# A change to a kernel

A Trainium2 kernel in raw Bass. Each change is traced through the code before it is run; then its result is given, and at the end why.

## The inputs

From the reference program:

~~~python
D_MODEL = 1024
BATCH = 1
SEQ = 128
DEPTH = 1
DEC_BATCH = 1
DEC_SEQ = 1024
PAST_LEN = 256
GRID_W = 64
N_RET_HEADS = 4
RET_DK = 256
RET_DV = 256
D_RET = N_RET_HEADS * RET_DV
D_QK = N_RET_HEADS * RET_DK
D_CONV = 1024
CONV_WIDTH = 31
D_FF = 2816
FFN_CONV_WIDTH = 3
CHUNK = 128
ROPE_BASE = 10000.0
EPS = 1e-6
GN_EPS = 1e-5
IN_COLS = 2 * D_QK + 2 * D_RET + 2 * D_CONV + 2 * D_MODEL
kernel_name = 'retention_conformer_convffn_dit_step'
_drawn_inputs = setup_inputs
def setup_inputs(seed: int = 0) -> dict:
    key = jax.random.key(seed)
    ks = jax.random.split(key, 32)
    def nrm(k, shape, scale):
        return jax.random.normal(k, shape, jnp.float32) * scale
    gamma = 1.0 - 2.0 ** (-5.0 - np.arange(N_RET_HEADS))
    base_logit = jnp.asarray(np.log(gamma) - np.log1p(-gamma), dtype=jnp.float32)
    st_shape = (DEC_BATCH, DEPTH, N_RET_HEADS, RET_DK, RET_DV)
    return {
        'x_prompt': nrm(ks[0], (BATCH, SEQ, D_MODEL), 1.0),
        'x_sample': nrm(ks[1], (DEC_BATCH, DEC_SEQ, D_MODEL), 1.0),
        'state_ret_fwd': nrm(ks[2], st_shape, 0.5),
        'state_ret_bwd': nrm(ks[3], st_shape, 0.5),
        'c': nrm(ks[4], (DEC_BATCH, D_MODEL), 1.0),
        'c_ctx': nrm(ks[5], (D_MODEL,), 1.0),
        'norm1_pre': 1.0 + nrm(ks[6], (DEPTH, D_MODEL), 0.1),
        'norm1_post': 1.0 + nrm(ks[7], (DEPTH, D_MODEL), 0.1),
        'norm2_pre': 1.0 + nrm(ks[8], (DEPTH, D_MODEL), 0.1),
        'norm2_post': 1.0 + nrm(ks[9], (DEPTH, D_MODEL), 0.1),
        'ada_w': nrm(ks[10], (DEPTH, D_MODEL, 6 * D_MODEL), D_MODEL ** -0.5),
        'ada_b': nrm(ks[11], (DEPTH, 6 * D_MODEL), 0.02),
        'w_in': nrm(ks[12], (DEPTH, D_MODEL, IN_COLS), D_MODEL ** -0.5),
        'ret_decay_fwd': base_logit[None] + nrm(ks[13], (DEPTH, N_RET_HEADS), 0.1),
        'ret_decay_bwd': base_logit[None] + nrm(ks[14], (DEPTH, N_RET_HEADS), 0.1),
        'ret_gn_w': 1.0 + nrm(ks[15], (DEPTH, D_RET), 0.1),
        'ret_w_out': nrm(ks[16], (DEPTH, D_RET, D_MODEL), D_RET ** -0.5),
        'conv_dw_w': nrm(ks[17], (DEPTH, CONV_WIDTH, D_CONV), CONV_WIDTH ** -0.5),
        'conv_dw_b': nrm(ks[18], (DEPTH, D_CONV), 0.02),
        'conv_ln_w': 1.0 + nrm(ks[19], (DEPTH, D_CONV), 0.1),
        'conv_ln_b': nrm(ks[20], (DEPTH, D_CONV), 0.02),
        'conv_w_out': nrm(ks[21], (DEPTH, D_CONV, D_MODEL), D_CONV ** -0.5),
        'w_mix_out': nrm(ks[22], (DEPTH, D_MODEL, D_MODEL), D_MODEL ** -0.5),
        'ffn_w_up': nrm(ks[23], (DEPTH, D_MODEL, 2 * D_FF), D_MODEL ** -0.5),
        'ffn_dw_w': nrm(ks[24], (DEPTH, FFN_CONV_WIDTH, 2 * D_FF), FFN_CONV_WIDTH ** -0.5),
        'ffn_dw_b': nrm(ks[25], (DEPTH, 2 * D_FF), 0.02),
        'ffn_w_down': nrm(ks[26], (DEPTH, D_FF, D_MODEL), D_FF ** -0.5),
    }
def setup_inputs(seed=0):
    import zlib
    import numpy as np
    out = dict(_drawn_inputs(seed))
    spreads = {}
    factors = {'state_ret_fwd': 27.526,
     'state_ret_bwd': 31.468,
     'conv_dw_b': 6.225,
     'conv_ln_b': 8.0,
     'ffn_dw_b': 5.188}
    for name, (base, spread) in spreads.items():
        noise = np.random.default_rng([zlib.crc32(name.encode()), seed]).standard_normal(out[name].shape)
        drawn = base * np.exp(spread * noise) if base else spread * noise
        out[name] = __import__('jax').numpy.asarray(drawn.astype(out[name].dtype))
    for name, factor in factors.items():
        out[name] = (out[name] * factor).astype(out[name].dtype)
    return out
~~~

## The kernel

This version passes the check below. Parts that the changes do not touch are left out, as marked.

~~~python
from contextlib import ExitStack
import numpy as np
import concourse.bass as bass
from concourse import mybir
P = 128
D = 1024
KT = D // P
LAT, CTX = 1024, 128
T = LAT + CTX
NT = T // P
NL = LAT // P
TG = 384
NTG = T // TG
TL = 192
NTL = T // TL
HEADS, DK, DV = 4, 256, 256
# ... lines 17 to 19 left out
FKT = FF // P
EPS, GN_EPS = 1e-6, 1e-5
GRID_W = 64
CHW = 1024
# ... lines 24 to 31 left out
AX = mybir.AxisListType
V_C, V_CC, V_N1PRE, V_N2PRE, V_LNW, V_LNB, V_CDB, V_N1POST, V_N2POST, V_ADAB = 0, 8, 16, 24, 32, 40, 48, 56, 64, 72
SH1, SC1, G1, SH2, SC2, G2 = range(6)
def shape_tables():
    nf = DK // 4
    inv = (10000.0 ** (-np.arange(nf, dtype=np.float32) / nf)).astype(np.float32)
    tok = np.arange(LAT)
# ... lines 39 to 47 left out
    scale = DK ** -0.5
    dist = np.stack([np.maximum(rel, 0), np.maximum(-rel, 0), (rel >= 0) * scale, (rel <= 0) * scale], 1)
    table = np.concatenate([pos, dist.reshape(P, 4 * P)], 1).astype(np.float32)
    return rope.reshape(NL, P, 4 * P), np.ascontiguousarray(table)
def build(nc, a, out_xp, out_xs, out_sf, out_sb):
    ctx = ExitStack()
    def sb(name, shape, dt=F32, stack=None):
        return (stack or ctx).enter_context(nc.sbuf_tensor(name, shape, dt))
    def sem(name):
        return ctx.enter_context(nc.semaphore(name))
    with ctx:
# ... lines 59 to 65 stand in the diff
        gain_d = nc.dram_tensor("gain_d", [64, P], F32, kind="Internal").ap()
        w_base = (nc.sbuf_base + 31) // 32 * 32
        W_hi = sb("W_hi", [P, 6, CHW], F32R)
        W_lo = sb("W_lo", [P, 6, CHW], F32R)
        W_raw = sb("W_raw", [P, 3, CHW])
        V0 = sb("V0", [P, P])
        VF = sb("VF", [P, 4 * FKT * 2])
        mod = sb("mod", [P, 48, 2])
        ident = sb("ident", [P, P])
        mean_w = sb("mean_w", [P, P])
        mst = sb("mst", [P, NT, 8])
        arena = (nc.sbuf_base + 31) // 32 * 32
        def at(name, shape, off, dt=F32):
            return nc.alloc_sbuf_tensor_at(name, shape, dt, offset=off)
# ... lines 80 to 105 left out
        gates = sb("gates", [P, 2, T], F32, s_U)
# ... lines 107 to 109 left out
        s_Q = ExitStack()
        gn_row = sb("gn_row", [P, D], F32, s_Q)
        gn_head = sb("gn_head", [P, 256], F32, s_Q)
        qk_st = sb("qk_st", [P, 3, 512], F32, s_Q)
        vg_st = sb("vg_st", [P, 3, 512], F32, s_Q)
        rope_c = sb("rope_c", [P, 512], F32, s_Q)
        rope_s = sb("rope_s", [P, 512], F32, s_Q)
        sb("rope_gap", [P, 2 * U_IN + 2 * T + 2 * U_OUT + 64 - (D + 256 + 6 * 512 + 2 * 512)], F32, s_Q)
# ... lines 118 to 127 stand in the diff
        qkvg = sb("qkvg", [P, NT, 4, 256], F32, s_R)
        S = sb("S", [P, NL, 2, 512], F32, s_R)
# ... lines 130 to 161 left out
        mask = sb("mask", [P, P], F32, s_R)
        mtmp = sb("mtmp", [P, 4, P], F32, s_R)
# ... lines 164 to 205 stand in the diff
            return (W_hi[:, s, :], W_lo[:, s, :]) if s < 6 else (W2_hi[:, s - 6, :], W2_lo[:, s - 6, :])
        def wraw(n, ring):
            s = n % ring
            return W_raw[:, s, :] if s < 3 else W2_raw[:, 0, :]
        def mslot(n):
# ... lines 211 to 214 left out
            return X_hi[:, n - 18, :], X_lo[:, n - 18, :]
# ... lines 216 to 228 left out
        q.dve_own = sem("dve_own")
# ... lines 230 to 240 left out
        q.ada_used = sem("ada_used")
# ... lines 242 to 258 left out
        q.adaU_ok = sem("adaU_ok")
# ... lines 260 to 308 left out
        q.rT_ok = sem("rT_ok")
        q.rT_s0 = sem("rT_s0")
# ... lines 311 to 319 stand in the diff
        q.mt_ev = sem("mt_ev")
        q.m_hi_ok = sem("m_hi_ok")
# ... lines 322 to 354 left out
        conv_st = [q.conv_st0, q.conv_st1]
        gate_st = [q.gate_st0, q.gate_st1]
# ... lines 357 to 360 left out
        cr_in = [sem(f"cr_in{g}") for g in range(NTG)]
# ... lines 362 to 379 left out
        def f_loads(i, role):
            if isinstance(i, int):
                return f_number(i, role) // 3 + 1
# ... lines 383 to 392 stand in the diff
        def T_number(j):
            return j + 1 if j < 2 else 2 * j + 1
# ... lines 395 to 402 left out
        def up_bank(kind, g):
            return (0, 1, 4)[g] if kind == 0 else (2, 3, 5)[g]
        block = ctx.enter_context(nc.Block())
        @block.sync
        def _(sp):
# ... lines 408 to 443 left out
            def q_chunk(h, e):
                g, j = e // 4, e % 4
                sp.wait_ge(q.w_lo, h * 8 + (32 + e - 3))
# ... lines 447 to 475 stand in the diff
                return gain_d[c * KT:(c + 1) * KT, :].rearrange("k p -> (k p)").partition_broadcast(P)
            wr, wc, wx = (a[n][0].rearrange("(k p) n -> p k n", p=P) for n in ("ret_w_out", "conv_w_out", "w_mix_out"))
            def m_chunk(n):
                if n == 0:
                    sp.wait_ge(q.w_lo, 64)
                if n >= 3:
# ... lines 482 to 488 stand in the diff
                    sp.dma_start(dst.rearrange("p (k n) -> p k n", k=2),
                                 wx[:, 2 * j:2 * j + 2, half * 512:(half + 1) * 512]).then_inc(wr_in[n % 3], 16)
# ... lines 491 to 498 left out
            def state_loads(h, first):
                for d, (name, slot) in enumerate((("state_ret_fwd", 0), ("state_ret_bwd", NL - 1))):
# ... lines 501 to 506 left out
            for s_ in qk_st_s + vg_st_s:
                sp.wait_ge(s_, 16 * 3)
# ... lines 509 to 513 left out
            for s_ in qk_st_s + vg_st_s:
                sp.wait_ge(s_, 16 * 3 * HEADS)
# ... lines 516 to 524 left out
            for s_, n in ((rT_s[0], 5), (rT_s[1], 4)):
# ... lines 526 to 547 stand in the diff
                if n < 8:
                    sp.dma_start(part_d[n], part_t[:, n % 2, :]).then_inc(part_st[n % 2], 16)
# ... lines 550 to 556 left out
            def xt_load(t):
# ... lines 558 to 560 left out
                sp.dma_start(xt[:, t % 2, :], x_of(t)).then_inc(xt_in[t % 2], 16)
# ... lines 562 to 571 left out
            def f_chunk(i, role):
# ... lines 573 to 577 left out
                else:
                    p, kind = role // 4, role % 2
                    sp.dma_start(dst.rearrange("p (k n) -> p k n", k=KT),
                                 wu[:, :, bass.ds(i * 256 + (p * P + kind * FF), P)]).then_inc(wr_in[f_raw(i, role)], 16)
# ... lines 582 to 591 left out
            for s_, n in ((xt_st[0], 5), (xt_st[1], 4)):
                sp.wait_ge(s_, 16 * n)
# ... lines 594 to 617 left out
        def _(pe):
            def mm(out, l, r, start, stop):
                return pe.matmul(out, l, r, start=start, stop=stop)
# ... lines 621 to 663 left out
            def u_step(i, e):
# ... lines 665 to 674 left out
                if e == 0 and not isinstance(i, int):
                    pe.wait_ge(q.adaU_ok, i)
# ... lines 677 to 684 left out
            def q_step(h, first):
                for n in range(18):
# ... lines 687 to 693 left out
                    for k in range(KT):
# ... lines 695 to 699 left out
                        mm(o, A_hi[:, t, k, :], wh, k == 0, False)
# ... lines 701 to 716 stand in the diff
            for h in range(1, HEADS):
# ... lines 718 to 727 left out
            def r_head(h, first):
# ... lines 729 to 779 left out
                for j in range(NT):
# ... lines 781 to 807 left out
                    mm(o, sm_hi[:, p, :], v_hi[:, p, :], True, False)
                    mm(o, sm_hi[:, p, :], v_lo[:, p, :], False, False)
                    mm(o, sm_lo[:, p, :], v_hi[:, p, :], False, True).then_inc(q.in_ps, 1)
# ... lines 811 to 814 left out
                turned(HEADS - 1, j)
# ... lines 816 to 830 stand in the diff
                        mm(o, wh[:, k, :], hi[:, k, tok], k == 0, False)
# ... lines 832 to 837 stand in the diff
                pe.wait_ge(q.t_dve, 5 * t + XN2)
# ... lines 839 to 841 left out
                for k in range(KT):
                    last = pe.transpose(ps[:, b0 + k // 4, (k % 4) * P:(k % 4 + 1) * P], mo[:, t % 2, k * P:(k + 1) * P], ident[:, :])
                last.then_inc(q.h2_ps, 1)
            for t in range(NT):
                for half in range(2):
# ... lines 847 to 849 left out
                    for k in range(KT):
# ... lines 851 to 853 left out
                        if half == 0 and t % 3 == 0:
                            pe.wait_ge(q.m_lo_ok, NTG * k + t // 3 + 1)
# ... lines 856 to 862 left out
            def up(i, p, kind, groups=range(NTG), first=False):
# ... lines 864 to 866 left out
                if not first:
                    pe.wait_ge((q.fa_ev, q.fg_ev)[kind], i * 2 + p)
# ... lines 869 to 872 left out
                if NTG - 1 in groups:
                    last.then_inc((q.fa_ps, q.fg_ps)[kind], 1)
            def down(i, first=False):
# ... lines 876 to 878 left out
                for n in range(2 * NT):
# ... lines 880 to 883 left out
                    tok, col = slice(t * P, (t + 1) * P), slice(half * 512, (half + 1) * 512)
# ... lines 885 to 916 left out
        def _(act):
            def copy(dst, src):
                return act.activation(dst, src, ACT.Copy)
# ... lines 920 to 935 left out
            for k in range(KT):
# ... lines 937 to 941 left out
                act.activation(h_[:, 0:LAT].rearrange("p (b n) -> p b n", b=2), ps[:, b:b + 2, :], ACT.Identity,
                               bias=mod[:, SH1 * KT + k, 0:1], scale=hscale[:, k, 0:1])
                act.activation(h_[:, LAT:T], ps[:, b + 2, 0:P], ACT.Identity,
                               bias=mod[:, SH1 * KT + k, 1:2], scale=hscale[:, k, 1:2]).then_inc(q.hT_f, 1)
# ... lines 946 to 997 left out
            act.wait_ge(q.ada_used, 48)
            for s_ in gate_st:
                act.wait_ge(s_, 16 * KT)
# ... lines 1001 to 1008 left out
            for s_ in conv_st:
                act.wait_ge(s_, 16 * KT)
# ... lines 1011 to 1015 left out
            def q_step(h, first, last):
# ... lines 1017 to 1028 left out
                for t in range(NT):
# ... lines 1030 to 1034 left out
                    src = ps[:, (9 + t) % 6, :]
                    copy(vg_st[:, t % 3, 0:256], src[:, 0:256])
# ... lines 1037 to 1062 stand in the diff
            act.wait_ge(q.dk_arg, 7)
            act.activation(dk_c[:, :, :], dk_a[:, :, :], ACT.Exp).then_inc(q.dk_exp, 1)
            act.wait_ge(q.gain_t, 1)
            copy(gmr[:, :], ps[0:64, 7, 0:P]).then_inc(q.gain_c, 1)
            for h in range(1, HEADS):
                q_step(h, False, h == HEADS - 1)
            def split_m(n):
                if n < 3:
                    act.wait_ge(q.q_ps, 18 * HEADS)
                elif n < 16:
                    act.wait_ge(q.mt_ps, NTG * (n - 2))
                else:
                    act.wait_ge(q.mt_ps, NTG * (14 if n == 16 else 15 if n == 17 else 16))
                act.wait_ge(wr_in[n % 3], 16 * (n // 3 + 1))
                copy(mslot(n)[0], wraw(n, 3)).then_inc(q.w_hi, 1)
            def r_head(h, first):
                for c in range(NT):
# ... lines 1080 to 1083 left out
                    copy(k_hi[:, s, :], qkvg[:, c, 1, :]).then_inc(q.kv_hi, 1)
                    act.wait_ge(q.vs_ok, h * NT + c + 1)
                    copy(vs_hi[:, s, :], vs[:, s, :]).then_inc(q.kv_hi, 1)
# ... lines 1087 to 1092 left out
                    if c == 6:
# ... lines 1094 to 1096 left out
                        for d in range(2):
                            ins = act.activation(mtmp[:, d, :], tab[:, NPOS + d * P:NPOS + (d + 1) * P], ACT.Exp,
                                                 scale=hd[:, 6 + d:7 + d])
                        ins.then_inc(q.mexp, 1)
                state_evac(h, NL - 1, first)
                if first:
                    for s_ in qk_st_s + vg_st_s:
                        act.wait_ge(s_, 16 * 3 * HEADS)
# ... lines 1105 to 1150 left out
            def state_evac(h, c, first):
# ... lines 1152 to 1161 left out
                else:
                    if not first:
                        act.wait_ge(q.st_f_st, h * 32)
                    copy(st_out[:, :, :, :], ps[:, b:b + 2, :].rearrange("p d (k e) -> p d k e", k=2)).then_inc(q.P_evac, 1)
# ... lines 1166 to 1169 left out
            def norm_root(h, j):
                p = j % 2
                act.wait_ge(q.gn_v, h * NT + (j + 1))
                act.activation(gstd[:, p, 1:2], gstd[:, p, 0:1], ACT.Sqrt).then_inc(q.gn_q, 1)
            def rT_out(h, j, first):
# ... lines 1175 to 1179 left out
                copy(rT_st[:, p, :, :].rearrange("p k n -> p (k n)"), ps[:, turned_bank(j), 0:256]).then_inc(q.rT_ok, 1)
# ... lines 1181 to 1196 left out
            def hi_part(g, raw, hi, which):
                act.wait_ge(cr_in[g], 16 * (which + 1))
                tok = slice(g * TG, (g + 1) * TG)
                for k in range(KT):
                    copy(hi[:, k, tok], raw[:, k, tok]).then_inc(q.cr_hi_ok, 1)
            def m_part(e):
                n, g = e // NTG - 8, e % NTG
                act.wait_ge(q.mt_ev, e + 1)
                t = slice(3 * g, 3 * g + 3)
                copy(m_hi[:, t, n, :], m_raw[:, t, n, :]).then_inc(q.m_hi_ok, 1)
            def split_f(i, role, used=None):
                if used is not None:
                    act.wait_ge(*used)
# ... lines 1210 to 1217 stand in the diff
                elif n == 14:
# ... lines 1219 to 1229 stand in the diff
                act.wait_ge(q.mo_ps, 2 * t + 2)
                if t:
                    act.wait_ge(q.t_act, 4 * (t - 1) + SQ_2)
                b0, b1 = mix_banks(t)
                act.activation(sq_junk[:, :].rearrange("p (b n) -> p b n", b=2), ps[:, b0:b1, :], ACT.Square,
                               accum_out=mst[:, t, 0:1]).then_inc(q.t_act, 1)
            def square_2(t):
                act.wait_ge(q.t_dve, 5 * t + X2)
                act.dma_start(x2_d[t], xt[:, t % 2, :]).then_inc(xt_st[t % 2], 16)
                act.wait_ge(q.t_act, 4 * t + SQ_1)
                act.activation(sq_junk[:, :], xt[:, t % 2, :], ACT.Square, accum_out=mst[:, t, 4:5]).then_inc(q.t_act, 1)
            def root(t, which):
                act.wait_ge(q.t_dve, 5 * t + (VAR_1, VAR_2)[which])
                c = 4 * which
                act.activation(mst[:, t, c + 2:c + 3], mst[:, t, c + 1:c + 2], ACT.Sqrt).then_inc(q.t_act, 1)
            def B_part(t):
                act.wait_ge(q.h2_ps, t + 1)
                b0, b1 = turn_banks(t)
                copy(B_hi[:, t, :, :].rearrange("p (b k) n -> p b (k n)", b=2), ps[:, b0:b1, :]).then_inc(q.B_hi_ok, 1)
            act.wait_ge(q.mt_ev, 16 * NTG)
# ... lines 1250 to 1263 left out
            def f_step(i, p, first=False):
                for kind in range(2):
                    ev, c0, cv = ((q.fa_ev, q.fa_c0, q.fa_c), (q.fg_ev, q.fg_c0, q.fg_c))[kind]
                    act.wait_ge((q.fa_ps, q.fg_ps)[kind], i * 2 + p + 1)
# ... lines 1268 to 1272 left out
                    copy(f_in[:, kind, 2 + LAT:2 + T], ps[:, b2, LAT - 2 * TG:TG]).then_inc(ev, 1)
                    act.wait_ge(ev, i * 2 + p + 1)
                    if not first:
                        act.wait_ge((q.gact_lo, q.fprod)[kind], i * 2 + p)
                    act.activation(f_cv[:, kind, :], f_in[:, kind, 1:1 + F_OUT], ACT.Identity,
                                   bias=VF[:, bass.ds(i * 2 + (6 * FKT + kind * FKT + p), 1)],
                                   scale=VF[:, bass.ds(i * 2 + (2 * FKT + kind * FKT + p), 1)]).then_inc(c0, 1)
# ... lines 1280 to 1472 left out
        def _(dve):
            steps = [0]
            def then(ins):
                steps[0] += 1
                ins.then_inc(q.dve_own, 1)
                dve.wait_ge(q.dve_own, steps[0])
# ... lines 1479 to 1541 left out
            def q_step(h, first):
                for t in range(NT):
# ... lines 1544 to 1548 left out
                    if t < NL:
# ... lines 1550 to 1555 left out
                        for a_ in range(2):
                            for s_ in range(2):
                                ins = dve.tensor_tensor(parts(rope_s[:, :])[:, s_, :, a_, :], parts(src)[:, s_, :, 1 - a_, :],
# ... lines 1559 to 1563 left out
                        dve.tensor_tensor(dst, rope_c[:, :], rope_s[:, :], ALU.add).then_inc(q.rope_ok, 1)
# ... lines 1565 to 1581 left out
            for m in (13, 11, 9, 7, 5, 3):
                then(dve.scalar_tensor_tensor(out=p_, in0=p_, scalar=1.0 / m, in1=zz, op0=ALU.add, op1=ALU.mult))
            then(dve.scalar_tensor_tensor(out=p_, in0=p_, scalar=1.0, in1=z_, op0=ALU.add, op1=ALU.mult))
            then(dve.tensor_scalar(p_, p_, 2.0, None, ALU.mult))
            then(dve.scalar_tensor_tensor(out=lg[:, :], in0=dec[:, :], scalar=0.0, in1=p_, op0=ALU.min, op1=ALU.subtract))
# ... lines 1587 to 1592 left out
            dve.wait_ge(q.dk_exp, 2)
# ... lines 1594 to 1621 stand in the diff
                if c == 0:
# ... lines 1623 to 1628 left out
                dve.scalar_tensor_tensor(out=S[:, c + 1, :, 0:256], in0=S[:, c, :, 0:256], scalar=hd[:, 4:5],
                                         in1=ps[:, 2 * (c % 2), :].rearrange("p (k e) -> p k e", k=2), op0=ALU.mult, op1=ALU.add).then_inc(q.Sscan, 1)
            def finish(h, j, first=False):
                p = j % 2
                dve.wait_ge(q.gn_q, h * NT + (j + 1))
                dve.reciprocal(gstd[:, p, 2:3], gstd[:, p, 1:2]).then_inc(q.gn_r, 1)
# ... lines 1635 to 1637 left out
                dve.tensor_scalar(o_y[:, p, :], o_o[:, p, :], bn2[:, p, 0:1], gstd[:, p, 2:3], ALU.subtract, ALU.mult).then_inc(q.y_ok, 1)
            def r_head(h, first):
# ... lines 1640 to 1643 left out
                for c in range(NT):
# ... lines 1645 to 1654 left out
                    if c == 8:
                        dve.wait_ge(q.mexp, h + 1)
                        for d in range(2):
                            ins = dve.tensor_tensor(mtmp[:, 2 + d, :], mtmp[:, d, :], tab[:, NPOS + (2 + d) * P:NPOS + (3 + d) * P], ALU.mult)
                        ins.then_inc(q.mask_ok, 1)
                        dve.wait_ge(q.mask_ok, h * 2 + 1)
                        dve.tensor_tensor(mask[:, :], mtmp[:, 2, :], mtmp[:, 3, :], ALU.add).then_inc(q.mask_ok, 1)
                if first:
                    for s_ in qk_st_s + vg_st_s:
                        dve.wait_ge(s_, 16 * 3 * HEADS)
                def T_part(j):
                    p = j % 2
                    dve.wait_ge(q.Tv_hi, h * 2 * NT + T_number(j))
                    dve.tensor_tensor(T_lo[:, p, :], ps[:, 4 + p, :], Fv(T_hi[:, p, :]), ALU.subtract).then_inc(q.T_lo_ok, 1)
# ... lines 1669 to 1680 left out
                def bwd(c):
                    dve.wait_ge(q.Sscan, h * 14 + (13 - c))
                    dve.scalar_tensor_tensor(out=S[:, c, :, 256:512], in0=S[:, c + 1, :, 256:512], scalar=hd[:, 5:6],
                                             in1=S[:, c, :, 256:512], op0=ALU.mult, op1=ALU.add).then_inc(q.Sscan, 1)
# ... lines 1685 to 1696 left out
                for j in range(NT):
# ... lines 1698 to 1701 left out
                    if j >= 1:
                        dve.wait_ge(q.oa_ok, h * NL + j)
                        dve.scalar_tensor_tensor(out=o_b[:, p, :], in0=ps[:, p, 256:512], scalar=hd[:, 1:2],
                                                 in1=o_a[:, p, :], op0=ALU.mult, op1=ALU.add).then_inc(q.ob_ok, 1)
# ... lines 1706 to 1711 left out
                    if j >= 1:
                        dve.wait_ge(q.ob_ok, h * NL + j)
                        dve.tensor_tensor(o_o[:, p, :], o_, o_b[:, p, :], ALU.add).then_inc(q.o_ok, 1)
# ... lines 1715 to 1722 left out
                    dve.tensor_scalar(gstd[:, p, 0:1], bn2[:, p, 1:2], GN_EPS, None, ALU.add).then_inc(q.gn_v, 1)
# ... lines 1724 to 1728 left out
            def lo_part(g, raw, hi, lo, which):
                tok = slice(g * TG, (g + 1) * TG)
# ... lines 1731 to 1737 stand in the diff
                    if g == 0:
                        dve.wait_ge(gate_in[n % 2], 16 * (n // 2 + 1))
# ... lines 1740 to 1752 stand in the diff
                    t = slice(3 * g, 3 * g + 3)
                    if g == 0:
# ... lines 1755 to 1773 stand in the diff
                dve.wait_ge(q.t_act, 4 * t + (SQ_1, SQ_2)[which])
                dve.tensor_scalar(mst[:, t, c + 1:c + 2], mst[:, t, c:c + 1], 1.0 / D, EPS, ALU.mult, ALU.add).then_inc(q.t_dve, 1)
            def residual(t):
                p = t % 2
                dve.wait_ge(q.t_act, 4 * t + ROOT_1)
                then(dve.reciprocal(mst[:, t, 3:4], mst[:, t, 2:3]))
# ... lines 1780 to 1788 left out
                dve.tensor_tensor(xt[:, p, :], xt[:, p, :], mo[:, p, :], ALU.add).then_inc(q.t_dve, 1)
            def second_norm(t):
# ... lines 1791 to 1795 left out
                dve.tensor_tensor(mo[:, p, :], mo[:, p, :], sh2_row[:, :], ALU.add).then_inc(q.t_dve, 1)
            def B_lo_part(t):
# ... lines 1798 to 1800 left out
                dve.tensor_tensor(flat(B_lo[:, t, :, :]), ps[:, b0:b1, :], Fv(flat(B_hi[:, t, :, :])), ALU.subtract).then_inc(q.B_lo_ok, 1)
# ... lines 1802 to 1880 left out
~~~

## The check

Each version is built for the chip and then run in the instruction-level simulator with its race detector on. The run must end, and the outputs must be finite and agree with the reference within bounds. A version can fail by a data race, a semaphore race, a deadlock, NaN or inf, wrong values, a read of memory that it has not written, or a refusal by the build. The simulator fills memory that was never written with NaN and refuses most reads of bytes that still belong to an earlier tile. The race detector takes semaphore waits and drains, with what follows from them, as order. Queue order serves between TensorE's matmuls and transposes, except in the row-tile case below; on another engine it does not order a compute instruction's write after an earlier compute instruction's read, whatever the distance. It also counts as data races, when nothing orders them, two engines on one PSUM bank and 32-partition quadrant, reads included; two matmuls from different row tiles of one tiling mode into one bank and quadrant; and two Pool instructions in which different Q7 cores both read or both write the same 16 partitions, the cores being counted from each operand's start partition. A wait on an engine's compute instruction covers its earlier compute instructions. Most reads of SBUF or PSUM bytes last written under another tensor's name are refused, padding included.

## Change 1, to the kernel above

~~~diff
--- before.py
+++ after.py
@@ -59,7 +59,6 @@
         conv_d = nc.dram_tensor("conv_d", [KT, P, T], F32, kind="Internal").ap()
         gate_d = nc.dram_tensor("gate_d", [2, KT, P, T], F32, kind="Internal").ap()
         qkvg_d = nc.dram_tensor("qkvg_d", [HEADS, NT, P, 1024], F32, kind="Internal").ap()
-        c_d = nc.dram_tensor("c_d", [KT, P, T], F32, kind="Internal").ap()
         part_d = nc.dram_tensor("part_d", [KT, P, T], F32, kind="Internal").ap()
         rT_d = nc.dram_tensor("rT_d", [KT, P, T], F32, kind="Internal").ap()
         x2_d = nc.dram_tensor("x2_d", [NT, P, D], F32, kind="Internal").ap()
@@ -118,10 +117,6 @@
         rope = sb("rope", [P, 3, 2, 256], F32, s_Q)
         gm1 = sb("gm1", [P, 64], F32, s_Q)
         gmr = sb("gmr", [64, P], F32, s_Q)
-        lnb = sb("lnb", [P, KT, TL], F32, s_Q)
-        ln_a = sb("ln_a", [P, TL], F32, s_Q)
-        ln_sq = sb("ln_sq", [P, 2, TL], F32, s_Q)
-        ln_acc = sb("ln_acc", [P, TL], F32, s_Q)
         s_Q.close()
         s_L.close()
         s_R = ExitStack()
@@ -164,42 +159,45 @@
         s_R.close()
         w_hi_at, w_lo_at = w_base, w_base + 6 * CHW * 4
         act_bytes = KT * T * 4
-        c_at = arena
-        r_at = arena + 2 * act_bytes
+        r_at = arena
+        c_at = arena + 2 * act_bytes
         c_hi = at("c_hi", [P, KT, T], c_at, F32R)
         c_lo = at("c_lo", [P, KT, T], c_at + act_bytes, F32R)
         c_raw = at("c_raw", [P, KT, T], c_at + act_bytes)
         r_hi = at("r_hi", [P, KT, T], r_at, F32R)
         r_lo = at("r_lo", [P, KT, T], r_at + act_bytes, F32R)
         r_raw = at("r_raw", [P, KT, T], r_at + act_bytes)
-        m_hi = at("m_hi", [P, NT, KT, P], c_at, F32R)
-        m_lo = at("m_lo", [P, NT, KT, P], c_at + act_bytes, F32R)
-        m_raw = at("m_raw", [P, NT, KT, P], c_at + act_bytes)
-        B_hi = at("B_hi", [P, NT, KT, P], c_at, F32R)
-        B_lo = at("B_lo", [P, NT, KT, P], c_at + act_bytes, F32R)
+        m_hi = at("m_hi", [P, NT, KT, P], r_at, F32R)
+        m_lo = at("m_lo", [P, NT, KT, P], r_at + act_bytes, F32R)
+        m_raw = at("m_raw", [P, NT, KT, P], r_at + act_bytes)
+        B_hi = at("B_hi", [P, NT, KT, P], r_at, F32R)
+        B_lo = at("B_lo", [P, NT, KT, P], r_at + act_bytes, F32R)
         gate_t = at("gate_t", [P, 2, T], w_hi_at + 3 * CHW * 4)
         part_t = at("part_t", [P, 2, T], w_lo_at + 3 * CHW * 4)
         sq_junk = at("sq_junk", [P, D], w_hi_at + 3 * CHW * 4)
         sh2_row = at("sh2_row", [P, D], w_lo_at + 3 * CHW * 4)
-        X_hi = at("X_hi", [P, 6, CHW], r_at, F32R)
-        X_lo = at("X_lo", [P, 6, CHW], r_at + 6 * CHW * 4, F32R)
-        mo = at("mo", [P, 2, D], r_at + 12 * CHW * 4)
-        xt = at("xt", [P, 2, D], r_at + 14 * CHW * 4)
-        g1_row = at("g1_row", [P, D], r_at + 16 * CHW * 4)
-        s2_row = at("s2_row", [P, D], r_at + 17 * CHW * 4)
-        y_acc = at("y_acc", [P, NT, D], r_at)
+        X_hi = at("X_hi", [P, 6, CHW], c_at, F32R)
+        X_lo = at("X_lo", [P, 6, CHW], c_at + 6 * CHW * 4, F32R)
+        mo = at("mo", [P, 2, D], c_at + 12 * CHW * 4)
+        xt = at("xt", [P, 2, D], c_at + 14 * CHW * 4)
+        g1_row = at("g1_row", [P, D], c_at + 16 * CHW * 4)
+        s2_row = at("s2_row", [P, D], c_at + 17 * CHW * 4)
+        y_acc = at("y_acc", [P, NT, D], c_at)
         up32 = lambda x: (x + 31) // 32 * 32
-        f_at = r_at + NT * D * 4
+        f_at = c_at + NT * D * 4
         fc_at = f_at + up32(2 * F_IN * 4)
         g_at = fc_at + up32(2 * F_OUT * 4)
         f_in = at("f_in", [P, 2, F_IN], f_at)
         f_cv = at("f_cv", [P, 2, F_OUT], fc_at)
         g_hi = at("g_hi", [P, 2, T], g_at, F32R)
         g_lo = at("g_lo", [P, 2, T], g_at + 2 * T * 4, F32R)
-        x2t = at("x2t", [P, NT, D], c_at)
-        g2_row = at("g2_row", [P, 2, D], c_at + NT * D * 4)
-        ej = at("ej", [P, D], c_at + (NT + 2) * D * 4)
-        est = at("est", [P, NT, 4], c_at + (NT + 3) * D * 4)
+        c_sq = at("c_sq", [P, KT, T], c_at)
+        ln_a = at("ln_a", [P, 2, TG], w_hi_at + 3 * CHW * 4 + 2 * T * 4)
+        ln_v = at("ln_v", [P, 2, TG], w_lo_at + 3 * CHW * 4 + 2 * T * 4)
+        x2t = at("x2t", [P, NT, D], r_at)
+        g2_row = at("g2_row", [P, 2, D], r_at + NT * D * 4)
+        ej = at("ej", [P, D], r_at + (NT + 2) * D * 4)
+        est = at("est", [P, NT, 4], r_at + (NT + 3) * D * 4)
         ps = ctx.enter_context(nc.psum_tensor("ps", [P, 8, 512], F32))
         def wslot(n, ring):
             s = n % ring
@@ -311,9 +309,8 @@
         q.rT_s1 = sem("rT_s1")
         q.ln_dve = sem("ln_dve")
         q.ln_act = sem("ln_act")
+        q.ln_own = sem("ln_own")
         q.ln_pe = sem("ln_pe")
-        q.ln_in = sem("ln_in")
-        q.c_st = sem("c_st")
         q.cr_hi_ok = sem("cr_hi_ok")
         q.cr_lo_ok = sem("cr_lo_ok")
         q.mt_ps = sem("mt_ps")
@@ -383,10 +380,17 @@
             return i * 2 + (1 + (role + 4 if role in (2, 3) else role - 2) // 3)
         SQ_1, ROOT_1, SQ_2, ROOT_2 = 1, 2, 3, 4
         VAR_1, MO, X2, VAR_2, XN2 = 1, 2, 3, 4, 5
-        LN_D, LN_A = KT + 4, 2 * KT + 1
-        LN_SUM, LN_CENTRED, LN_ACC, LN_VAR, LN_SCALED = 1, 2, 2, KT + 3, KT + 4
-        LN_PE = {8: (0, 0), 11: (1, 0), 13: (0, 1), 16: (1, 1)}
-        LN_AT = {9: (0, 0), 10: (1, 0), 12: (2, 0), 14: (0, 1), 15: (1, 1), 17: (2, 1)}
+        LN_MEAN, LN_VAR = {2: 0, 5: 1, 8: 2}, {6: 0, 9: 1, 13: 2}
+        LN_PE_MEAN, LN_PE_VAR = (1, 2, 4), (3, 5, 6)
+        LN_DVE = {0: [("sum", 0)], 3: [("centre", 0), ("sum", 1)], 5: [("squares", 0)], 6: [("centre", 1), ("eps", 0), ("sum", 2)],
+                  8: [("scale", 0), ("squares", 1)], 9: [("centre", 2), ("eps", 1)], 11: [("scale", 1), ("squares", 2)],
+                  13: [("split", 0), ("eps", 2)], 15: [("scale", 2)], 17: [("split", 1)], 20: [("split", 2)]}
+        LN_ACT = {4: [("square", 0)], 6: [("square", 1), ("root", 0)], 8: [("silu", 0)], 9: [("square", 2), ("root", 1)],
+                  11: [("silu", 1)], 13: [("root", 2)], 15: [("silu", 2)]}
+        ln_done = {}
+        for plan in (LN_DVE, LN_ACT):
+            made = [x for e in sorted(plan) for x in plan[e] if x[0] not in ("split", "silu")]
+            ln_done.update({x: n + 1 for n, x in enumerate(made)})
         OUT = [NL] + list(range(NL))
         def turned_bank(j):
             return 2 if j < NT - 2 else 4 + (j - (NT - 2))
@@ -447,29 +451,11 @@
                 for s in range(2):
                     sp.dma_start(wraw(e, 4).rearrange("p (k s n) -> p k s n", k=2, s=2)[:, :, s, :],
                                  w_in_s[:, 2 * j:2 * j + 2, 2 * g + s, bass.ds(h * 256, 256)]).then_inc(wl_in[e % 4], 16)
-            def ln_load(l):
-                if l == 0:
-                    for s_ in conv_st:
-                        sp.wait_ge(s_, 16 * KT)
-                    sp.wait_ge(q.ada_used, 48)
-                    for s_ in gate_st:
-                        sp.wait_ge(s_, 16 * KT)
-                else:
-                    sp.wait_ge(q.c_st, 16 * l)
-                sp.dma_start(lnb[:, :, :], conv_d[:, :, l * TL:(l + 1) * TL].rearrange("k p n -> p k n")).then_inc(q.ln_in, 16)
             for e in range(8):
                 q_chunk(0, e)
-            for e in range(8):
-                q_chunk(1, e)
             for h in range(1, HEADS):
-                ln_load(2 * (h - 1))
-                if h + 1 < HEADS:
-                    for e in range(4):
-                        q_chunk(h + 1, e)
-                ln_load(2 * (h - 1) + 1)
-                if h + 1 < HEADS:
-                    for e in range(4, 8):
-                        q_chunk(h + 1, e)
+                for e in range(8):
+                    q_chunk(h, e)
             sp.wait_ge(q.gain_c, 1)
             sp.dma_start(gain_d, gmr[:, :]).then_inc(q.gain_st, 16)
             def row_of(c):
@@ -482,7 +468,7 @@
                     sp.wait_ge(q.w_lo, N_L + n - 2)
                 dst = wraw(n, 3)
                 if n < 16:
-                    w, m = (wc, n) if n < 8 else (wr, n - 8)
+                    w, m = (wr, n) if n < 8 else (wc, n - 8)
                     sp.dma_start(dst.rearrange("p (k n) -> p k n", k=KT), w[:, :, m * P:(m + 1) * P]).then_inc(wr_in[n % 3], 16)
                 else:
                     half, j = (n - 16) // 4, (n - 16) % 4
@@ -526,22 +512,20 @@
                 sp.wait_ge(s_, 16 * n * HEADS)
             sp.sem_inc(q.mem_free, 1)
             def gate_load(n):
-                w, m = (1, n) if n < 8 else (0, n - 8)
+                w, m = (0, n) if n < 8 else (1, n - 8)
                 sp.dma_start(gate_t[:, n % 2, :], gate_d[w, m]).then_inc(gate_in[n % 2], 16)
             def part_load(n):
                 sp.wait_ge(part_st[n % 2], 16 * 4)
                 sp.dma_start(part_t[:, n % 2, :], part_d[n - 8]).then_inc(part_in[n % 2], 16)
-            for s_ in [q.c_st]:
-                sp.wait_ge(s_, 16 * NTL)
             for g in range(NTG):
                 tok = slice(g * TG, (g + 1) * TG)
-                sp.dma_start(c_raw[:, :, tok], c_d[:, :, tok].rearrange("k p n -> p k n")).then_inc(cr_in[g], 16)
+                sp.dma_start(r_raw[:, :, tok], rT_d[:, :, tok].rearrange("k p n -> p k n")).then_inc(cr_in[g], 16)
             gate_load(0)
             gate_load(1)
             for g in range(NTG):
                 tok = slice(g * TG, (g + 1) * TG)
-                sp.wait_ge(q.cr_hi_ok, KT * (g + 1))
-                sp.dma_start(r_raw[:, :, tok], rT_d[:, :, tok].rearrange("k p n -> p k n")).then_inc(cr_in[g], 16)
+                sp.wait_ge(cr_in[g], 16)
+                sp.dma_start(c_raw[:, :, tok], conv_d[:, :, tok].rearrange("k p n -> p k n")).then_inc(cr_in[g], 16)
             for n in range(16):
                 m_chunk(n + 3)
                 sp.wait_ge(q.mt_ev, NTG * (n + 1))
@@ -701,16 +685,6 @@
                         mm(o, A_hi[:, t, k, :], wl, False, False)
                         last = mm(o, A_lo[:, t, k, :], wh, False, k == KT - 1)
                     last.then_inc(q.q_ps, 1)
-                    if not first and n in LN_PE:
-                        l = 2 * (h - 1) + LN_PE[n][1]
-                        (ln_mean, ln_var)[LN_PE[n][0]](l)
-            def ln_mean(l):
-                pe.wait_ge(q.ln_dve, LN_D * l + LN_SUM)
-                pe.wait_ge(q.adaU_ok, 4)
-                mm(ps[:, 6, 0:TL], mean_w[:, :], ln_a[:, :], True, True).then_inc(q.ln_pe, 1)
-            def ln_var(l):
-                pe.wait_ge(q.ln_dve, LN_D * l + LN_ACC + KT)
-                mm(ps[:, 6, 0:TL], mean_w[:, :], ln_acc[:, :], True, True).then_inc(q.ln_pe, 1)
             q_step(0, True)
             pe.wait_ge(q.mod_ok, 4)
             pe.transpose(ps[0:64, 7, 0:P], gm1[:, :], ident[:, :]).then_inc(q.gain_t, 1)
@@ -816,15 +790,15 @@
             pe.wait_ge(q.rT_ok, HEADS * NT)
             pe.wait_ge(q.o_ok, HEADS * NT)
             def tile(n):
-                hi, lo = (c_hi, c_lo) if n < 8 else (r_hi, r_lo)
+                hi, lo = (r_hi, r_lo) if n < 8 else (c_hi, c_lo)
                 pe.wait_ge(q.w_lo, N_L + n + 1)
                 wh, wl = (x.rearrange("p (k n) -> p k n", k=KT) for x in mslot(n))
                 for g in range(NTG):
                     e = NTG * n + g
-                    if e >= 2:
-                        pe.wait_ge(q.mt_ev, e - 1)
+                    if e >= 4:
+                        pe.wait_ge(q.mt_ev, e - 3)
                     tok = slice(g * TG, (g + 1) * TG)
-                    o = ps[:, e % 2, 0:TG]
+                    o = ps[:, e % 4, 0:TG]
                     for k in range(KT):
                         if n in (0, 8):
                             pe.wait_ge(q.cr_lo_ok, n // 8 * NTG * KT + g * KT + k + 1)
@@ -832,6 +806,16 @@
                         mm(o, wh[:, k, :], lo[:, k, tok], False, False)
                         last = mm(o, wl[:, k, :], hi[:, k, tok], False, k == KT - 1)
                     last.then_inc(q.mt_ps, 1)
+                    if e in LN_MEAN:
+                        ln_mean(LN_MEAN[e])
+                    if e in LN_VAR:
+                        ln_var(LN_VAR[e])
+            def ln_mean(g):
+                pe.wait_ge(q.ln_dve, ln_done["sum", g])
+                mm(ps[:, 6, 0:TG], mean_w[:, :], ln_a[:, g % 2, :], True, True).then_inc(q.ln_pe, 1)
+            def ln_var(g):
+                pe.wait_ge(q.ln_dve, ln_done["squares", g])
+                mm(ps[:, 7, 0:TG], mean_w[:, :], ln_v[:, g % 2, :], True, True).then_inc(q.ln_pe, 1)
             for n in range(16):
                 tile(n)
             def h2_turns(t):
@@ -1037,26 +1021,7 @@
                     act.activation(vg_st[:, t % 3, 256:512], src[:, 256:512], ACT.Silu).then_inc(q.vg_evac, 1)
                     if t:
                         vg_store(t - 1)
-                    if not first and 9 + t in LN_AT:
-                        step, l = LN_AT[9 + t]
-                        (ln_squares, ln_root, ln_silu)[step](2 * (h - 1) + l)
                 vg_store(NT - 1)
-            def ln_squares(l):
-                act.wait_ge(q.ln_dve, LN_D * l + LN_CENTRED)
-                for k in range(KT):
-                    if k >= 2:
-                        act.wait_ge(q.ln_dve, LN_D * l + LN_ACC + k - 1)
-                    act.activation(ln_sq[:, k % 2, :], lnb[:, k, :], ACT.Square).then_inc(q.ln_act, 1)
-            def ln_root(l):
-                act.wait_ge(q.ln_dve, LN_D * l + LN_VAR)
-                act.activation(ln_a[:, :], ln_acc[:, :], ACT.Sqrt).then_inc(q.ln_act, 1)
-            def ln_silu(l):
-                act.wait_ge(q.ln_dve, LN_D * l + LN_SCALED)
-                for k in range(KT):
-                    act.activation(lnb[:, k, :], lnb[:, k, :], ACT.Silu, bias=V0[:, V_LNB + k:V_LNB + k + 1],
-                                   scale=V0[:, V_LNW + k:V_LNW + k + 1]).then_inc(q.ln_act, 1)
-                act.wait_ge(q.ln_act, LN_A * (l + 1))
-                act.dma_start(c_d[:, :, l * TL:(l + 1) * TL].rearrange("k p n -> p k n"), lnb[:, :, :]).then_inc(q.c_st, 16)
             q_step(0, True, False)
             act.wait_ge(q.dk_arg, 1)
             act.activation(lgt[:, 1, :], lgt[:, 0, :], ACT.Exp, scale=-1.0).then_inc(q.dk_exp, 1)
@@ -1210,8 +1175,25 @@
                 slot = f_raw(i, role)
                 act.wait_ge(wr_in[slot], (f_loads(i, role) + M_CHUNKS // 3) * 16)
                 copy(W_hi[:, role, :], W_raw[:, slot, :]).then_inc(q.w_hi, 1)
+            def ln_square(g):
+                act.wait_ge(q.ln_dve, ln_done["centre", g])
+                tok = slice(g * TG, (g + 1) * TG)
+                act.activation(c_sq[:, :, tok], c_raw[:, :, tok], ACT.Square).then_inc(q.ln_act, 1)
+            def ln_root(g):
+                act.wait_ge(q.ln_dve, ln_done["eps", g])
+                act.activation(ln_v[:, g % 2, :], ln_v[:, g % 2, :], ACT.Sqrt).then_inc(q.ln_act, 1)
+            def ln_silu(g):
+                act.wait_ge(q.ln_dve, ln_done["scale", g])
+                tok = slice(g * TG, (g + 1) * TG)
+                for k in range(KT):
+                    act.activation(c_raw[:, k, tok], c_raw[:, k, tok], ACT.Silu, bias=V0[:, V_LNB + k:V_LNB + k + 1],
+                                   scale=V0[:, V_LNW + k:V_LNW + k + 1]).then_inc(q.ln_own, 1)
+                for k in range(KT):
+                    act.wait_ge(q.ln_own, KT * g + k + 1)
+                    copy(c_hi[:, k, tok], c_raw[:, k, tok]).then_inc(q.cr_hi_ok, 1)
+            ln_step = {"square": ln_square, "root": ln_root, "silu": ln_silu}
             for g in range(NTG):
-                hi_part(g, c_raw, c_hi, 0)
+                hi_part(g, r_raw, r_hi, 0)
             for n in range(16):
                 if n + 3 < 16:
                     split_m(n + 3)
@@ -1219,11 +1201,11 @@
                     split_m(16)
                 elif n == 15:
                     split_m(17)
-                if 2 <= n < 2 + NTG:
-                    hi_part(n - 2, r_raw, r_hi, 1)
-                if n >= 8:
-                    for g in range(NTG):
-                        m_part(NTG * n + g)
+                for e in range(NTG * n, NTG * n + NTG):
+                    for what, g in LN_ACT.get(e, ()):
+                        ln_step[what](g)
+                    if n >= 8:
+                        m_part(e)
             for n in range(18, M_CHUNKS):
                 split_m(n)
             def square_1(t):
@@ -1594,28 +1576,8 @@
             then(dve.tensor_scalar(dkt[:, :, 0:2], dk_c[:, :, 0:2], DK ** -0.5, None, ALU.mult))
             then(dve.tensor_copy(dkt[:, :, 2:6], dk_c[:, :, 2:6]))
             then(dve.tensor_copy(dkt[:, :, 6:8], lg[:, :].rearrange("p (d h) -> p h d", d=2)))
-            def ln_group(l):
-                dve.wait_ge(q.ln_in, 16 * (l + 1))
-                dve.tensor_reduce(ln_a[:, :], lnb[:, :, :].rearrange("p k t -> p t k"), AX.X, ALU.add).then_inc(q.ln_dve, 1)
-                dve.wait_ge(q.ln_pe, 2 * l + 1)
-                over_k = lambda x: x.unsqueeze(1).broadcast_to([P, KT, TL])
-                dve.tensor_tensor(lnb[:, :, :], lnb[:, :, :], over_k(ps[:, 6, 0:TL]), ALU.subtract).then_inc(q.ln_dve, 1)
-                for k in range(KT):
-                    dve.wait_ge(q.ln_act, LN_A * l + k + 1)
-                    if k:
-                        dve.wait_ge(q.ln_dve, LN_D * l + LN_ACC + k)
-                        dve.tensor_tensor(ln_acc[:, :], ln_acc[:, :], ln_sq[:, k % 2, :], ALU.add).then_inc(q.ln_dve, 1)
-                    else:
-                        dve.tensor_copy(ln_acc[:, :], ln_sq[:, k % 2, :]).then_inc(q.ln_dve, 1)
-                dve.wait_ge(q.ln_pe, 2 * l + 2)
-                dve.tensor_scalar(ln_acc[:, :], ps[:, 6, 0:TL], GN_EPS, None, ALU.add).then_inc(q.ln_dve, 1)
-                dve.wait_ge(q.ln_act, LN_A * l + KT + 1)
-                then(dve.reciprocal(ln_acc[:, :], ln_a[:, :]))
-                dve.tensor_tensor(lnb[:, :, :], lnb[:, :, :], over_k(ln_acc[:, :]), ALU.mult).then_inc(q.ln_dve, 1)
             for h in range(1, HEADS):
                 q_step(h, False)
-                ln_group(2 * (h - 1))
-                ln_group(2 * (h - 1) + 1)
             dve.wait_ge(q.q_ps, 18 * HEADS)
             def fwd(h, c, first):
                 dve.wait_ge(q.P_ps, h * NT + c + 1)
@@ -1731,7 +1693,7 @@
                 for k in range(KT):
                     dve.wait_ge(q.cr_hi_ok, (which * NTG + g) * KT + k + 1)
                     dve.tensor_tensor(lo[:, k, tok], raw[:, k, tok], Fv(hi[:, k, tok]), ALU.subtract).then_inc(q.cr_lo_ok, 1)
-            def c_tile(n):
+            def first_tile(n):
                 for g in range(NTG):
                     e = NTG * n + g
                     tok = slice(g * TG, (g + 1) * TG)
@@ -1740,13 +1702,15 @@
                         if n >= 2:
                             dve.wait_ge(part_st[n % 2], 16 * (n // 2))
                     dve.wait_ge(q.mt_ps, e + 1)
-                    dve.tensor_tensor(part_t[:, n % 2, tok], ps[:, e % 2, 0:TG], gate_t[:, n % 2, tok], ALU.mult).then_inc(q.mt_ev, 1)
+                    dve.tensor_tensor(part_t[:, n % 2, tok], ps[:, e % 4, 0:TG], gate_t[:, n % 2, tok], ALU.mult).then_inc(q.mt_ev, 1)
+                    for what, lg_ in LN_DVE.get(e, ()):
+                        ln_step[what](lg_)
             def m_lo_part(e):
                 n, g = e // NTG - 8, e % NTG
                 t = slice(3 * g, 3 * g + 3)
                 dve.wait_ge(q.m_hi_ok, e - 8 * NTG + 1)
                 dve.tensor_tensor(m_lo[:, t, n, :], m_raw[:, t, n, :], Fv(m_hi[:, t, n, :]), ALU.subtract).then_inc(q.m_lo_ok, 1)
-            def r_tile(n):
+            def second_tile(n):
                 for g in range(NTG):
                     e = NTG * n + g
                     tok = slice(g * TG, (g + 1) * TG)
@@ -1755,19 +1719,42 @@
                         dve.wait_ge(gate_in[n % 2], 16 * (n // 2 + 1))
                         dve.wait_ge(part_in[n % 2], 16 * (n // 2 - 3))
                     dve.wait_ge(q.mt_ps, e + 1)
-                    then(dve.tensor_tensor(gate_t[:, n % 2, tok], ps[:, e % 2, 0:TG], gate_t[:, n % 2, tok], ALU.mult))
+                    then(dve.tensor_tensor(gate_t[:, n % 2, tok], ps[:, e % 4, 0:TG], gate_t[:, n % 2, tok], ALU.mult))
                     dve.tensor_tensor(m_raw[:, t, n - 8, :], gate_t[:, n % 2, tok].rearrange("p (t n) -> p t n", n=P),
                                       part_t[:, n % 2, tok].rearrange("p (t n) -> p t n", n=P), ALU.add).then_inc(q.mt_ev, 1)
                     if e > 8 * NTG:
                         m_lo_part(e - 1)
+            def ln_sum(g):
+                dve.wait_ge(cr_in[g], 32)
+                tok = slice(g * TG, (g + 1) * TG)
+                if g >= 2:
+                    dve.wait_ge(q.ln_pe, LN_PE_MEAN[g - 2])
+                dve.tensor_reduce(ln_a[:, g % 2, :], c_raw[:, :, tok].rearrange("p k t -> p t k"), AX.X, ALU.add).then_inc(q.ln_dve, 1)
+            over_k = lambda x: x.unsqueeze(1).broadcast_to([P, KT, TG])
+            def ln_centre(g):
+                dve.wait_ge(q.ln_pe, LN_PE_MEAN[g])
+                tok = slice(g * TG, (g + 1) * TG)
+                dve.tensor_tensor(c_raw[:, :, tok], c_raw[:, :, tok], over_k(ps[:, 6, 0:TG]), ALU.subtract).then_inc(q.ln_dve, 1)
+            def ln_squares(g):
+                dve.wait_ge(q.ln_act, ln_done["square", g])
+                tok = slice(g * TG, (g + 1) * TG)
+                dve.tensor_reduce(ln_v[:, g % 2, :], c_sq[:, :, tok].rearrange("p k t -> p t k"), AX.X, ALU.add).then_inc(q.ln_dve, 1)
+            def ln_eps(g):
+                dve.wait_ge(q.ln_pe, LN_PE_VAR[g])
+                dve.tensor_scalar(ln_v[:, g % 2, :], ps[:, 7, 0:TG], GN_EPS, None, ALU.add).then_inc(q.ln_dve, 1)
+            def ln_scale(g):
+                dve.wait_ge(q.ln_act, ln_done["root", g])
+                then(dve.reciprocal(ln_v[:, g % 2, :], ln_v[:, g % 2, :]))
+                tok = slice(g * TG, (g + 1) * TG)
+                dve.tensor_tensor(c_raw[:, :, tok], c_raw[:, :, tok], over_k(ln_v[:, g % 2, :]), ALU.mult).then_inc(q.ln_dve, 1)
+            ln_step = {"sum": ln_sum, "centre": ln_centre, "squares": ln_squares, "eps": ln_eps, "scale": ln_scale,
+                       "split": lambda g: lo_part(g, c_raw, c_hi, c_lo, 1)}
             for g in range(NTG):
-                lo_part(g, c_raw, c_hi, c_lo, 0)
+                lo_part(g, r_raw, r_hi, r_lo, 0)
             for n in range(8):
-                c_tile(n)
-                if 2 <= n < 2 + NTG:
-                    lo_part(n - 2, r_raw, r_hi, r_lo, 1)
+                first_tile(n)
             for n in range(8, 16):
-                r_tile(n)
+                second_tile(n)
             m_lo_part(16 * NTG - 1)
             def variance(t, which):
                 c = 4 * which
~~~

### Trace

**Step 1. Inventory in diff order.**
- `c_d` is removed from DRAM.
- `lnb`, `ln_a`, `ln_sq`, `ln_acc` leave the end of stack `s_Q`.
- `r_at = arena`, `c_at = arena + 2 * act_bytes`. The tensors `m_*`, `B_*`, `x2t`, `g2_row`, `ej`, `est` move to `r_at`; `X_*`, `mo`, `xt`, the rows, `y_acc` and `f_*` move to `c_at`. New: `c_sq`, `ln_a`, `ln_v`.
- Semaphores: `ln_own` added, `ln_in` and `c_st` removed.
- Tables `LN_DVE`, `LN_ACT`, `LN_MEAN`, `LN_VAR`, `ln_done` are added.
- SP: `ln_load` goes; the weights, gates and loads swap so that r comes first.
- PE: LN matmuls move from `q_step` to `tile`; tile banks become `e % 4`; LN uses banks 6 and 7.
- ACT and DVE: LN moves into the merge loop.

**Step 2. Bytes.** `act_bytes` is 8·1152·4 = 36864. `X_hi` through `s2_row` is 18·4096 = 73728, exactly the two c regions. `W_hi` has 24576 bytes; `ln_a` begins at 12288 + 9216 = 21504 and takes 2·384·4 = 3072, ending at 24576. `ln_v` does the same in `W_lo`. Neither meets `gate_t` or `part_t`. The `mslot` lines for n < 18 are left out; `gate_t` already takes slots 3 and 4 and part of 5 during this phase.

**Step 3. Did SP lose an order with `ln_load`?** The deleted code made SP wait `conv_st`, `gate_st` and `ada_used`, and SP now reads `conv_d` and `gate_d`. ACT still has `for s_ in gate_st: act.wait_ge(s_, 16 * KT)` and the same for `conv_st`, before its `q_step`. ACT's `vg_store` follows those waits, and SP runs `sp.wait_ge(s_, 16 * 3 * HEADS)` on `vg_st_s`. The stores are therefore ordered before SP's loads through ACT. `rT_d` is covered by SP's `rT_s` waits.

**Step 4. `cr_in[g]`.** The r load adds 16. SP waits 16 before issuing the c load, which brings it to 32. `hi_part` waits 16 for r; `ln_sum` waits 32 for c. Only one DMA is in flight on each semaphore, so no intermediate count misleads. c now lands at arena + 110592 without the old `cr_hi_ok` wait. It comes after `sp.sem_inc(q.mem_free, 1)`, beyond SP's waits on the previous phase; some of those waits are left out.

**Step 5. Counts.** DVE: sum0=1, centre0=2, sum1=3, squares0=4, centre1=5, eps0=6, sum2=7, scale0=8, squares1=9, centre2=10, eps1=11, scale1=12, squares2=13, eps2=14, scale2=15. ACT: square0=1, square1=2, root0=3, square2=4, root1=5, root2=6. Split and silu count on `cr_lo_ok`, `ln_own` and `cr_hi_ok`, and are excluded from `made`. PE: after e=2 mean0=1, e=5 mean1=2, e=6 var0=3, e=8 mean2=4, e=9 var1=5, e=13 var2=6. These equal (1,2,4) and (3,5,6).

**Step 6. Can the engines lock?**
- e=0: DVE issues sum0. PE's mean0 after e=2 gets it. DVE at e=3 gets mean0 and makes sum1, which feeds mean1 after e=5.
- ACT n=1 begins with `split_m(4)`, needing `mt_ps` 6. PE's e=5 needs only `mt_ev` 2 and posts 6 before mean1. Square0 follows, so DVE's squares0 at e=5 advances. Chunk 4's load needs SP past `mt_ev` 3, posted at e=2.
- e=6: PE posts 7, then var0 needs `ln_dve` 4, from e=5. DVE centre1 and eps0 then run.
- e=8: `split_m(5)` needs `mt_ps` 9, and PE's e=8 needs `mt_ev` 5. Root0 follows eps0; scale0 follows root0; silu0 waits 8.
- e=9 to 11: var1 needs 9, made at e=8; ACT n=3 needs `mt_ps` 12, whose e=11 needs `mt_ev` 8. Scale1 needs root1, which comes after eps1 from e=9.
- e=13: var2 needs 13, from e=11. Split0 needs silu0, from ACT n=2. Root2 in ACT n=4 needs `mt_ps` 15; e=14 needs `mt_ev` 11.
- e=15: scale2 needs root2, whose ACT trip depends on chunk 7, loaded after `mt_ev` 12. Split2 at e=20 needs silu2 at ACT n=5, which needs `mt_ps` 18; e=17 needs `mt_ev` 14, available.
Each wait points to an earlier event, so the chain drains.

**Step 7. SBUF hazards.** Centre overwrites `c_raw` after sum read it: the `ln_pe` wait covers sum through PE. Scale overwrites after ACT's square read: root lies after square on `ln_act`. Silu overwrites after scale through `ln_dve`, and each copy to `c_hi` waits `ln_own` KT·g+k+1. `lo_part` waits `cr_hi_ok` 24+8g+k+1, matching r's 24 followed by c's groups.
`c_sq` shares bytes with `c_hi`. Group 1's squares is 9 and silu1 waits 12, so the read is over; group 2 is 13 against 15. Token slices agree in both layouts, and matmuls read only `c_hi` bytes written after `c_sq`.
Slot reuse: sum2 writes `ln_a` slot 0 after `ln_pe` 1. Squares2 writes `ln_v` slot 0, last read by scale0 (8); it waits `ln_act` 4, and square2 waited `ln_dve` 10. That is ordered.

**Step 8. PSUM.** Tile e reuses the bank of e−4 and waits `mt_ev` e−3, precisely that evacuation. Bank 6: mean1 waits 3, past centre0 (2); mean2 waits 7, past centre1 (5). Bank 7: var1 waits 9, past eps0 (6); var2 waits 13, past eps1 (11). On entry, PE's waits on all `rT_ok` and `o_ok` cover earlier ACT and DVE readers, which also replaces the removed `adaU_ok` wait.

**Step 9. The exit from banks 2 and 3.** DVE's last tile reads are now e=44..47 in banks 0..3, where formerly they were only in 0 and 1. Could the first mix matmul write bank 2 while DVE reads e=46? The visible wait for k=0 is `m_lo_ok` 1, which does not cover e=46. `mix_banks` and the mix loop's first lines are left out. A bank pair starting at 0 would already have needed the final `mt_ev`, and one at 4 or above would not overlap; a start at 2 without such a wait would collide. The printed lines show no collision, and the question remains a residual risk.

**Step 10. Legality and values.** `c_sq` and the reductions use three-dimensional patterns with dim 0 as the partition. The PSUM page of the Trainium skill allows VectorE at most one tensor input from PSUM, and centre has one. The LN matmul's 384 columns fit a bank. `wr` pairs with gate 0 and r, `wc` with gate 1 and c, the same pairing as before with the summands exchanged. The helper dictionaries are defined before the loops that call them, and `lg_` keeps `g` intact in `first_tile`.

**Step 11. Weighing.** No fault follows from the printed lines. The riskiest new access is the `c_hi` write over `c_sq`, closed by silu's `ln_done["scale", g]` wait. The hidden mix bank assignment is the main doubt, and it would show as a PSUM data race. The forecast is a pass.

Verdict before the run: it passes the check (chance of passing: 73 in 100).

### Result

The version passed the check.

## Why change 1 passed

A near version failed with a data race:

~~~text
RaceCondition: Single-core race (core 0)
WRITE(ln_a_76) without proper synchronization with prior op READ(ln_a_76) which is PE instruction #5830, but this WRITE is only synchronized with PE instructions through #5829.
Prior Instruction I-5201 :  PE Matmult wait:S[ln_dve]>=7 out=[dt.float32@ps_set+3072:[[4096, 128], [1, 384]]] in=[dt.float32@ln_a_76_set:[[768, 128], [1, 384]], dt.float32@mean_w_set:[[128, 128], [1, 128]]] start_tensor_calc=True stop_tensor_calc=True tile_size=(128, 128) tile_position=(0, 0)  update:S[ln_pe]++1
[cut]
~~~

From that version to this one:

~~~diff
--- before.py
+++ after.py
@@ -1745,7 +1745,7 @@
             def ln_scale(g):
                 dve.wait_ge(q.ln_act, ln_done["root", g])
-                then(dve.reciprocal(ln_a[:, g % 2, :], ln_v[:, g % 2, :]))
+                then(dve.reciprocal(ln_v[:, g % 2, :], ln_v[:, g % 2, :]))
                 tok = slice(g * TG, (g + 1) * TG)
-                dve.tensor_tensor(c_raw[:, :, tok], c_raw[:, :, tok], over_k(ln_a[:, g % 2, :]), ALU.mult).then_inc(q.ln_dve, 1)
+                dve.tensor_tensor(c_raw[:, :, tok], c_raw[:, :, tok], over_k(ln_v[:, g % 2, :]), ALU.mult).then_inc(q.ln_dve, 1)
             ln_step = {"sum": ln_sum, "centre": ln_centre, "squares": ln_squares, "eps": ln_eps, "scale": ln_scale,
                        "split": lambda g: lo_part(g, c_raw, c_hi, c_lo, 1)}
~~~

The easiest place to break is the scratch row that `ln_scale` overwrites. In this version `dve.reciprocal(ln_v[:, g % 2, :], ln_v[:, g % 2, :])` works in place. Its wait on `ln_done["root", g]` follows `ln_eps`, which waited `LN_PE_VAR[g]`, so PE's variance read of that row is over. `squares` 2 refills slot 0 only after `ln_act` 4, and square 2 waited `ln_dve` 10, past scale 0 at 8.

The near version wrote the reciprocal into `ln_a[:, g % 2, :]`. `sum` 2 (`ln_dve` 7, at e=6) had already put group 2's sums in slot 0. The message's matmul has `wait:S[ln_dve]>=7`, so it is mean 2, which PE issues after tile e=8. The write is likely scale 0, also at e=8. It had waited `mt_ps` 9, the last matmul of that tile, and root 0, but not `ln_pe` 4. That fits "only synchronized with PE instructions through #5829" against the reader's #5830.

The deciding rule, from the check's text and the message, is that a write needs semaphore order after another engine's earlier read. Had the write come first, mean 2 would have read reciprocals instead of sums (not run).

On a chip. No chip run of this version is shown, and a pass in the simulator leaves that open.

The trace in hindsight. Steps 5 and 7 decided it: the recounted `ln_dve`, `ln_act` and `ln_pe` values and the slot reuse. Step 7 checked `sum` 2 on `ln_a` slot 0 and `squares` 2 on `ln_v` slot 0. It did not ask which row the reciprocal overwrites, or whether PE still had to read it, which is the fault of the near version.

Step 9 rested on the left-out `mix_banks` and the mix loop's first lines; the result settles that doubt for the simulator only. Step 3 rested on the left-out body of `vg_store`. Step 8 could not see what else `adaU_ok` ordered, and step 4 leaned partly on unseen waits.

To carry over. When layer-norm groups are interleaved over two-slot scratch rows, check every write to a slot, temporaries such as a reciprocal included, against the next group's pending read on another engine, not only against the same group's reads.
